# A change to a kernel

A Trainium2 kernel in raw Bass. Each change is traced through the code before it is run; then its result is given, and at the end why.

## The inputs

From the reference program:

~~~python
D_MODEL = 2048
BATCH = 1
SEQ = 256
DEPTH = 1
DEC_BATCH = 8
DEC_SEQ = 4
PAST_LEN = 2048
PAGE_SIZE = 128
D_MIX = D_MODEL
D_RG = D_MIX // 2
D_SC = D_MIX - D_RG
RG_HEADS = 16
RG_HEAD_DIM = D_RG // RG_HEADS
RG_CONV_W = 4
RG_C = 8.0
SC_GROUPS = 16
SC_CONV_W = 3
D_IN = 2 * D_RG + 3 * D_SC
N_MEM = 256
XA_HEADS = 4
XA_HEAD_DIM = D_MODEL // XA_HEADS
N_GROUPS = 4
EXPERTS_PER_GROUP = 4
N_EXPERTS = N_GROUPS * EXPERTS_PER_GROUP
TOP_K = 2
D_FF = D_MODEL // 4
EPS = 1e-6
kernel_name = "hymba_rglru_shortconv_memxattn_hmoe_step"
~~~

## The kernel

This version passes the check below. Parts that the changes do not touch are left out, as marked.

~~~python
import math
from contextlib import ExitStack
import numpy as np
import concourse.bass as bass
from concourse import mybir
ALU = mybir.AluOpType
ACT = mybir.ActivationFunctionType
AX = mybir.AxisListType
F32 = mybir.dt.float32
I32 = mybir.dt.int32
P = 128
D = 2048
DB = D // P
TP = 256
NB, ST = 8, 4
T = TP + NB * ST
RG = D // 2
# ... lines 18 to 20 left out
NH = 4
HB = DB // NH
NG, EG = 4, 4
NE = NG * EG
TOP_K = 2
# ... lines 26 to 33 left out
SLOTS = 8
TW = 512
KT = 4
C = 64
NJ = 2 * -(-((TOP_K * T + NE * (C - 1)) // C) // 2)
# ... lines 39 to 44 left out
    ROWS[_n] = _r
    _r += _c
# ... lines 47 to 53 stand in the diff
    TILE[_n] = _t
    _t += _c
UNIT, _u = {}, 0
for _n, _c in (("x", 3), ("mem", 2), ("pack", 1), ("x_stat", 1), ("mem_stat", 1), ("w_in", 8), ("gates", 2),
# ... lines 58 to 70 stand in the diff
    def __init__(self, sem):
        self.sem, self.n, self.i, self.per = sem, 0, None, 0
    def tick(self, ins, by=1):
        ins.then_inc(self.sem, by)
# ... lines 75 to 80 left out
        self.i, self.per, self.start = i, per, self.n
# ... lines 82 to 88 left out
def build(nc, a, o):
    ctx = ExitStack()
    with ctx:
        def sb(name, shape, dt=F32):
            return ctx.enter_context(nc.sbuf_tensor(name, shape, dt))
        def sem(name):
            return ctx.enter_context(nc.semaphore(name))
        ring = sb("ring", [P, SLOTS, KT * TW])
        xT = sb("xT", [P, DB, T])
        hT = sb("hT", [P, DB, T])
        mT = sb("mT", [P, DB, NM])
        kv_stage = sb("kv_stage", [P, 2, 2, TW])
        vec = sb("vec", [P, GB, NROWS])
        ident = sb("ident", [P, P])
        mean_d = sb("mean_d", [P, 32])
        mean_g = sb("mean_g", [P, 32])
        ones = sb("ones", [P, P])
        rstd = sb("rstd", [P, 2, T])
        small = sb("small", [P, 8, GB])
        consts = sb("consts", [P, 8])
        states = sb("states", [P, GB, NSTATE])
# ... lines 110 to 115 stand in the diff
        seq_mask = sb("seq_mask", [P, NB])
        loops = sb("loops", [1, 1], I32)
        A = sb("A", [P, 17100])
        def cut(at, *shape):
            n = math.prod(shape)
            v = A[:, at:at + n]
            if len(shape) == 2:
                v = v.rearrange("p (a b) -> p a b", b=shape[1])
            if len(shape) == 3:
                v = v.rearrange("p (a b c) -> p a b c", b=shape[1], c=shape[2])
            return v, at + n
        x_nat, at = cut(0, 3, D)
        mem_nat, at = cut(at, 2, D)
        pack, at = cut(at, RG)
        mem_sq, at = cut(at, DB, NM)
        rgx, at = cut(0, GB, XP)
        gelu, at = cut(at, GB, T)
        scb, at = cut(at, GB, T)
        usc, at = cut(at, GB, UP)
        xc, at = cut(at, GB, XO)
        HG = GB // 2
        gr, at = cut(at, HG, XO)
        gi, at = cut(at, HG, XO)
        ge, at = cut(at, HG, XO)
        gE, at = cut(at, HG, XO)
# ... lines 141 to 145 left out
        qT, at = cut(0, DB, T)
        kT, at = cut(at, DB, NM)
        pr, at = cut(at, 2 * NH, NM)
        pT, at = cut(at, 2, NH * TP)
        st, at = cut(at, 4, 2 * NH)
        o_nat, at = cut(at, TW)
        A_all, A = A, mT[:, :, :].rearrange("p a b -> p (a b)")
        lg, at = cut(0, 3, NG + NE)
        gt, at = cut(at, 3, 20 * 4)
        same_logit, at = cut(at, NG + NE)
        gate16, at = cut(at, 3, NE)
        mask16, at = cut(at, 3, NE)
# ... lines 158 to 166 stand in the diff
        silu, at = cut(at, TW)
        act_nat, at = cut(at, TW)
# ... lines 169 to 181 stand in the diff
        tile_used = sem("tile_used")
        unit_done = sem("unit_done")
        half_free = [sem("half0_free"), sem("half1_free")]
        x_loaded, mem_loaded, pack_loaded, wbd_loaded, wr_loaded = map(
            sem, ("x_loaded", "mem_loaded", "pack_loaded", "wbd_loaded", "wr_loaded"))
        consts_set, wbd_zeroed, wr_zeroed = map(sem, ("consts_set", "wbd_zeroed", "wr_zeroed"))
        partial_ready = sem("partial_ready")
        dve_step, pool_step = sem("dve_step"), sem("pool_step")
        squares_ready = sem("squares_ready")
        mem_sq_ready = sem("mem_sq_ready")
        h_ready = sem("h_ready")
# ... lines 193 to 195 left out
        clamp_ready, exp_ready, mult_in_ready, mult_ready, scanned = map(
            sem, ("clamp_ready", "exp_ready", "mult_in_ready", "mult_ready", "scanned"))
        kv_stored = [sem("kv_stored0"), sem("kv_stored1")]
        states_ready, states_stored = sem("states_ready"), sem("states_stored")
        max_ready, probs_scaled = sem("max_ready"), sem("probs_scaled")
# ... lines 201 to 206 stand in the diff
            return UNIT[("gates", "gates_b")[h]] + n
        def gain(name, b):
            return vec[:, b % GB, ROWS[name] + b // GB:ROWS[name] + b // GB + 1]
        def plus(n, i, per):
            return n if i is None else n + i * per
        def start_unit(pe, u, i=None, per=0):
            if u >= 2:
                pe.wait_ge(half_free[u % 2], plus(2 * (u // 2), i, per))
        def read_out(eng, u, i=None, per=0):
            eng.wait_ge(half_free[u % 2], plus(2 * (u // 2) + 2, i, per))
        def after_event(eng, e, i=None, per=0):
            eng.wait_ge(unit_done, plus(e + 1, i, per))
        def after_tile(eng, t, i=None, per=0):
            eng.wait_ge(tile_used, plus(t + 1, i, per))
        def bank(u, b):
            return ps[:, 4 * (u % 2) + b, :]
        def half(u, n=T, banks=4):
            return ps[:, 4 * (u % 2):4 * (u % 2) + banks, 0:n]
# ... lines 225 to 227 left out
            return x.rearrange("p (b k) n -> p b k n", k=4)
        def wait_tile(pe, t, i=None, per=8):
# ... lines 230 to 243 stand in the diff
        block = ctx.enter_context(nc.Block())
        @block.sync
        def _(sp):
            sp.dma_start(x_nat[:, 0:2, :], a["x_prompt"][0].rearrange("(c p) d -> p c d", p=P)).then_inc(x_loaded, 16)
            sp.dma_start(x_nat[0:NB * ST, 2, :], a["x_sample"].rearrange("b t d -> (b t) d")).then_inc(x_loaded, 16)
            for name, rows in (("norm_mix", 2), ("norm_xattn", 2), ("norm_mem", 2), ("norm_moe", 2), ("rg_conv_w", CW),
# ... lines 250 to 252 left out
                src = a[name]
                if name == "norm_final":
                    src = src.rearrange("(r c) -> r c", c=RG)
                elif name.startswith("norm") and rows == 2:
                    src = src[0].rearrange("(r c) -> r c", c=RG)
# ... lines 258 to 273 left out
            def load_tile(t, dst, src, i=None, per=8):
                if t >= SLOTS:
                    v = t - SLOTS + 1
                    sp.wait_ge(tile_used, v if i is None else v + i * per)
                sp.dma_start(dst, src).then_inc(ring_loaded[t % SLOTS], 16)
# ... lines 279 to 310 left out
            sp.wait_ge(kv_stored[0], 16 * 4)
            sp.wait_ge(kv_stored[1], 16 * 4)
            prompt_tiles(t + 4 * NB - 4, 0)
# ... lines 314 to 341 stand in the diff
                    sp.dma_start(o["y_sample"].rearrange("b t d -> (b t) d"), y_nat[0:NB * ST, 2, :]
                                 ).then_inc(y_stored, 16)
            sp.wait_ge(y_stored, 16 * 3)
        @block.gpsimd
        def _(pool):
# ... lines 347 to 358 left out
            nc.gpsimd.affine_select(out=before[:, :], in_=ones[:, :], compare_op=ALU.is_gt, fill=0.0, base=0,
                                    pattern=[[1, P]], channel_multiplier=-1).then_inc(consts_set, 1)
            nc.gpsimd.iota(place_iota[:, :, :], pattern=[[0, 2], [1, C]], base=0, channel_multiplier=0,
                           allow_small_or_imprecise_dtypes=True).then_inc(consts_set, 1)
            nc.gpsimd.affine_select(out=seq_select[:, :], in_=ones[:, 0:NH * NB], compare_op=ALU.is_gt, fill=0.0, base=1,
                                    pattern=[[-ST, NH * NB]], channel_multiplier=1).then_inc(consts_set, 1)
# ... lines 365 to 370 stand in the diff
                    pool.dma_start(mem_out[n][:, :, g * TW:(g + 1) * TW], kv_stage[:, g % 2, :, :]
# ... lines 372 to 374 left out
            def out_rows(name, r0, n):
                dst = o[name][0]
                if len(dst.shape) == 3:
                    dst = dst.rearrange("b r c -> (b r) c")
# ... lines 379 to 387 left out
        def _(pe):
# ... lines 389 to 405 left out
            def stat(name, parts, squares, partial, i=None, per=0, groups=True):
                u = UNIT[name]
                start_unit(pe, u, i, per)
                for b, (w, sq, blocks, n) in enumerate(parts):
                    for k in blocks:
                        if groups and k % 4 == 0:
                            pe.wait_ge(squares, partial[0] + k // 4 + 1)
                        elif k == 0:
                            pe.wait_ge(squares, partial[0])
                        c = 32 * (k % 4)
                        m = mm(bank(u, b)[c:c + 32, 0:n], w[:, :], sq[:, k, :], start=(k < blocks[0] + 4),
                               stop=(k > blocks[-1] - 4))
                m.then_inc(unit_done, 1)
                pe.wait_ge(partial_ready, partial[1])
                for b, (w, sq, blocks, n) in enumerate(parts):
                    m = mm(bank(u, 2 + b)[:, 0:n], ones[:, :], rstd[:, partial[2] + b, 0:n], start=True, stop=True)
                m.then_inc(unit_done, 1)
# ... lines 423 to 565 left out
            m.then_inc(unit_done, 1)
            u = UNIT["logits"]
# ... lines 568 to 690 stand in the diff
                    m = nc.tensor.transpose(bank(u, b // 4)[0:rows, b % 4 * P:(b % 4 + 1) * P],
                                            hT[:, b, c * P:c * P + rows], ident[:, :])
                m.then_inc(unit_done, 1)
        @block.scalar
        def _(act):
            fn, copy = nc.scalar.activation, nc.scalar.copy
# ... lines 697 to 748 left out
            for n, name in enumerate(("w_k", "w_v")):
# ... lines 750 to 753 left out
                for g in range(4):
# ... lines 755 to 758 left out
                    copy(kv_stage[:, g % 2, :, :], half(u, TW, 2)).then_inc(half_free[u % 2], 2)
            u = UNIT["states"]
            after_event(act, EVENT["states"])
            act.wait_ge(kv_stored[0], 16 * 4)
# ... lines 763 to 771 stand in the diff
            for g in range(4):
                u = UNIT["w_q"] + g
                after_tile(act, TILE["w_q"] + 4 * g + 3)
                copy(qT[:, 4 * g:4 * g + 4, :], half(u)).then_inc(half_free[u % 2], 2)
# ... lines 776 to 793 left out
            for c in range(2):
                act.wait_ge(max_ready, NB + 1 + c)
                for h in range(NH):
                    n = NH * c + h
                    m = fn(pr[:, n, :], bank(u + c, h // 2)[:, h % 2 * NM:(h % 2 + 1) * NM], ACT.Exp,
                           bias=st[:, 1, n:n + 1], scale=SCALE, accum_out=st[:, 2, n:n + 1])
# ... lines 800 to 858 stand in the diff
                u = UNIT["y"] + c
                after_event(act, EVENT["y"] + c, n_loops, PE_EVENTS)
# ... lines 861 to 863 left out
        def _(dve):
            step = Count(dve_step)
            v = nc.vector
            tt, ts, stt = v.tensor_tensor, v.tensor_scalar, v.scalar_tensor_tensor
            def then(ins):
                step.tick(ins)
                dve.wait_ge(dve_step, step.value())
# ... lines 871 to 879 left out
            stt(out=small[:, 0, :], in0=lam, scalar=-1.0, in1=lam, op0=ALU.mult, op1=ALU.max).then_inc(lam_in, 1)
            def partial(name, count, banks, at=0, n=T, i=None):
                u = UNIT[name]
# ... lines 883 to 889 stand in the diff
                            op0=ALU.mult, op1=ALU.mult)
# ... lines 891 to 1097 left out
            def first_max(x, top, onehot, tmp):
                then(v.tensor_reduce(top, x, AX.X, ALU.max))
                then(tt(tmp, x, over(top, 4), ALU.is_equal))
                then(tt(tmp, tmp, w4.unsqueeze(1).broadcast_to([P, 3, 4]), ALU.mult))
# ... lines 1102 to 1119 stand in the diff
            tt(G(3), lg[:, :, 0:NG], over(G(0, 1), 4), ALU.subtract).then_inc(gate_in, 1)
            by_expert = gt[:, :, 4 * 5:4 * 9].rearrange("p c (g j) -> p c g j", g=NG)
# ... lines 1122 to 1131 left out
            tt(G(16, 1), G(13, 1), G(10, 1), ALU.subtract).then_inc(gate_in, 1)
            dve.wait_ge(gate_exp, 2)
            then(tt(G(2), G(11), G(14), ALU.add))
# ... lines 1135 to 1143 stand in the diff
            then(tt(G(11), G(11), over(G(18, 1), 4), ALU.mult))
            then(tt(G(18, 1), G(18, 1), G(17, 1), ALU.mult))
# ... lines 1146 to 1155 left out
                        op0=ALU.add, op1=ALU.mult)
            then(m)
# ... lines 1158 to 1184 stand in the diff
                for s in range(2):
                    if isinstance(p, int) and p == 0 and s == 0:
                        first = job_first[:, 0:1]
                        cols = lambda x: x[:, :, 0:1]
                    else:
                        g = p * 2 + s
                        e = dve.value_load(expert_of[0:1, bass.ds(g, 1)], min_val=0, max_val=NE - 1)
                        first = job_first[:, bass.ds(g, 1)]
                        cols = lambda x: x[:, :, bass.ds(e, 1)]
                    v.tensor_copy(job_gate[:, :, s:s + 1], cols(gate16))
                    then(ts(shifted[:, s, 0:3], cols(posm).rearrange("p c o -> p (c o)"), first, None, ALU.subtract))
# ... lines 1196 to 1245 stand in the diff
            step.leave_dynamic(n_loops)
            pair(n_loops, True)
            partial("final_stat", 6, 1, i=n_loops)
            apply_norm("norm_final", UNIT["final_stat"], xT, hT, range(DB), rstd[:, 0, :], T, h_ready, n_loops)
            for c in range(3):
                rows = P if c < 2 else NB * ST
# ... lines 1252 to 1280 left out
~~~

## The check

Each version is built for the chip and then run in the instruction-level simulator with its race detector on. The run must end, and the outputs must be finite and agree with the reference within bounds. A version can fail by a data race, a semaphore race, a deadlock, NaN or inf, wrong values, a read of memory that it has not written, or a refusal by the build. The simulator fills memory that was never written with NaN and refuses most reads of bytes that still belong to an earlier tile.

## Change 1, to the kernel above

~~~diff
--- before.py
+++ after.py
@@ -47,7 +47,8 @@
 NROWS = _r
 S_CONV, S_H, S_SC = 0, (1 + NB) * (CW - 1), (1 + NB) * CW
 NSTATE = S_SC + (1 + NB) * (SW - 1)
-PU, PE_EVENTS = 12, 9
+PE_EVENTS, MOE_SLOTS = 7, 12
+NX = NJ - NE
 TILE, _t = {}, 0
 for _n, _c in (("w_in", 32), ("w_last", 8), ("w_k", 16), ("w_v", 16), ("w_out", 16), ("w_q", 16), ("keys_0", 2),
                ("attention", 4 * NB), ("prompt_v", 2), ("w_o", 16), ("moe", 24)):
@@ -58,13 +59,13 @@
                ("w_last", 2), ("gates_b", 2),
                ("w_k", 4), ("mix_stat", 1), ("w_v", 4), ("states", 1), ("w_out", 4), ("xattn_stat", 1), ("w_q", 4),
                ("keys_0", 2), ("sample", 5 * NB), ("prompt", 7), ("w_o", 4), ("moe_stat", 1), ("router", 1), ("logits", 1), ("h_tok", 3),
-               ("places", 1), ("moe", 12), ("final_stat", 1), ("y", 3)):
+               ("places", 1), ("final_stat", 1), ("y", 3)):
     UNIT[_n] = _u
     _u += _c
 EVENT, _e = {}, 0
 for _n, _c in (("x", 3), ("mem", 2), ("pack", 1), ("x_stat", 2), ("mem_stat", 2), ("gates", 4), ("mix_stat", 2),
                ("states", 1), ("xattn_stat", 2), ("sample", 2 * NB), ("prompt", 6), ("moe_stat", 2), ("router", 1), ("logits", 1),
-               ("h_tok", 3), ("places", 1), ("moe", 9), ("final_stat", 2), ("y", 3)):
+               ("h_tok", 3), ("places", 1), ("pick_0", 1), ("moe", 6), ("final_stat", 2), ("y", 3)):
     EVENT[_n] = _e
     _e += _c
 class Count:
@@ -110,6 +111,7 @@
         wr = sb("wr", [P, DB, 32])
         rbias = sb("rbias", [P, NG + NE])
         before = sb("before", [P, P])
+        before_rep = sb("before_rep", [P, P])
         place_iota = sb("place_iota", [P, 2, C])
         expert_of = sb("expert_of", [1, NJ], I32)
         seq_select = sb("seq_select", [P, NH * NB])
@@ -158,9 +160,9 @@
         posm, at = cut(at, 3, NE)
         w4, at = cut(at, 4)
         tab, at = cut(at, 6, NE)
-        cmp, at = cut(at, NJ, NE)
-        jt, at = cut(at, 6, NJ)
-        job_first = jt[:, 5, :]
+        cmp, at = cut(at, NX, NE)
+        jt, at = cut(at, 5, NX)
+        job_first, at = cut(at, NJ)
         shifted, at = cut(at, 2, 4)
         job_gate, at = cut(at, 3, 2)
         place_gate, at = cut(at, 2)
@@ -169,13 +171,18 @@
         actT, at = cut(at, 2, KT, C)
         assert at <= DB * NM
         A = A_all
-        h_tok, at = cut(0, 3, D)
+        h_tok, at = cut(0, 2, D)
+        h_sam, at = cut(at, TW)
         pick, at = cut(at, 3, 2 * C)
         spread, at = cut(at, T)
-        x_pair, at = cut(at, D)
         xe, at = cut(at, DB, 2 * C)
         y_pair, at = cut(at, D)
+        more_slots, at = cut(at, 3, KT * TW)
+        assert at <= 17100
+        h_rep = xe
         y_nat = ring[:, 0:3, :]
+        moe_slots = [ring[:, (TILE["moe"] + n) % SLOTS, :] for n in range(SLOTS)] + [more_slots[:, n, :] for n in range(3)]
+        moe_slots.append(kv_stage[:, :, :, :].rearrange("p a b c -> p (a b c)"))
         states_nat = kv_stage[:, :, :, :].rearrange("p a b c -> p (a b c)")[:, 0:RG]
         ps = ctx.enter_context(nc.psum_tensor("ps", [P, 8, 512], F32))
         ring_loaded = [sem(f"ring_loaded{s}") for s in range(SLOTS)]
@@ -201,6 +208,10 @@
         gate_in, gate_exp, mask_ready, jobs_ready = map(sem, ("gate_in", "gate_exp", "mask_ready", "jobs_ready"))
         pick_ready, silu_ready = sem("pick_ready"), sem("silu_ready")
         y_stored = sem("y_stored")
+        moe_loaded = [sem(f"moe_loaded{n}") for n in range(MOE_SLOTS)]
+        h_rep_ready = sem("h_rep_ready")
+        place_out, act_out, product_out, low_banks_out, high_banks_out = map(
+            sem, ("place_out", "act_out", "product_out", "low_banks_out", "high_banks_out"))
         def G(n, w=4):
             return gt[:, :, 4 * n:4 * n + w]
         def gates_unit(h, n):
@@ -230,14 +241,18 @@
             pe.wait_ge(ring_loaded[t % SLOTS], plus(16 * (t // SLOTS + 1), i, 16 * per // SLOTS))
         def tile_of(t):
             return ring[:, t % SLOTS, :].rearrange("p (k n) -> p k n", k=KT)
+        def moe_tile(m):
+            return moe_slots[m % MOE_SLOTS]
+        def wait_moe_tile(pe, m, i=None):
+            pe.wait_ge(moe_loaded[m % MOE_SLOTS], plus(16 * (m // MOE_SLOTS + 1), i, 32))
         def sample_cols(x, lead, per):
             return x.rearrange("p (b t) -> p b t", t=lead + ST)[:, :, lead + ST - per:]
         def tiles_of(w):
             return w.rearrange("(g k p) m -> g p k m", k=KT, p=P)
         w_in, w_out, w_q, w_k, w_v, w_o = (tiles_of(a[n][0]) for n in (
             "w_in", "w_out", "xa_w_q", "xa_w_k", "xa_w_v", "xa_w_o"))
-        e_gate = a["expert_w_gate"][0].rearrange("e (g k p) f -> e g p k f", k=KT, p=P)
-        e_up = a["expert_w_up"][0].rearrange("e (g k p) f -> e g p k f", k=KT, p=P)
+        e_gate = a["expert_w_gate"][0].rearrange("e (p g k) f -> e g p k f", k=KT, p=P)
+        e_up = a["expert_w_up"][0].rearrange("e (p g k) f -> e g p k f", k=KT, p=P)
         e_down = a["expert_w_down"][0].rearrange("e (k p) m -> e p k m", p=P)
         cache = [a[n][0].rearrange("b (c p) h d -> b c p (h d)", p=P) for n in ("cache_mem_k", "cache_mem_v")]
         mem_out = [o[n][0].rearrange("b (c p) h d -> p (b c) (h d)", p=P) for n in ("p_mem_k", "p_mem_v")]
@@ -314,28 +329,40 @@
             cache_tiles(t + 4 * NB - 2, 1, NB - 1)
             prompt_tiles(TILE["prompt_v"], 1)
             load_matrix("w_o", w_o, 2)
-            def branch_tiles(e, t, i=None):
+            def moe_load(m, src, i=None):
+                if m >= MOE_SLOTS:
+                    sp.wait_ge(tile_used, plus(TILE["moe"] + m - MOE_SLOTS + 1, i, 24))
+                elif m < SLOTS:
+                    sp.wait_ge(tile_used, TILE["moe"] - SLOTS + m + 1)
+                else:
+                    sp.wait_ge(tile_used, TILE["w_o"])
+                    if m == MOE_SLOTS - 1:
+                        sp.wait_ge(states_stored, 16 * 6)
+                sp.dma_start(moe_tile(m), src).then_inc(moe_loaded[m % MOE_SLOTS], 16)
+            def branch_tiles(e, m, tiles, i=None):
+                for j in tiles:
+                    src = (e_gate, e_up)[j % 2][bass.ds(e, 1), j // 2].rearrange("o p k f -> (o p) (k f)")
+                    moe_load(m + j, src, i)
+            def down_tiles(experts, m, i=None):
                 for j in range(8):
-                    src = (e_gate, e_up)[j % 2][bass.ds(e, 1), j // 2].rearrange("o p k f -> (o p) k f")
-                    load_tile(t + j, tile_of(t + j), src, i, per=24)
-            branch_tiles(0, TILE["moe"])
+                    moe_load(m + j, e_down[bass.ds(experts[j % 2], 1), :, j // 2].rearrange("o p m -> (o p) m"), i)
+            branch_tiles(0, 0, range(8))
+            branch_tiles(1, 8, range(4))
             sp.wait_ge(jobs_ready, 2)
-            def pair_of_jobs(i, last):
-                t = TILE["moe"] + 8
-                experts = [sp.value_load(expert_of[0:1, bass.ds(i * 2 + n, 1)], min_val=0, max_val=NE - 1)
-                           for n in range(2 if last else 3)]
-                branch_tiles(experts[1], t, i)
-                for j in range(8):
-                    src = e_down[bass.ds(experts[j % 2], 1), :, :, j // 2 * TW:(j // 2 + 1) * TW]
-                    load_tile(t + 8 + j, tile_of(t + 8 + j), src.rearrange("o p k f -> (o p) k f"), i, per=24)
-                if not last:
-                    branch_tiles(experts[2], t + 16, i)
+            def expert(g):
+                return sp.value_load(expert_of[0:1, bass.ds(g, 1)], min_val=0, max_val=NE - 1)
             n_loops = sp.value_load(loops[0:1, 0:1], min_val=NE // 2 - 1, max_val=NJ // 2 - 1)
             with sp.Fori(0, n_loops) as i:
-                pair_of_jobs(i, False)
-            pair_of_jobs(n_loops, True)
-            for c in range(3):
-                read_out(sp, UNIT["y"] + c, n_loops, PU)
+                experts = [expert(i * 2 + n) for n in range(4)]
+                branch_tiles(experts[1], 8, range(4, 8), i)
+                down_tiles(experts, 16, i)
+                branch_tiles(experts[2], 24, range(8), i)
+                branch_tiles(experts[3], 32, range(4), i)
+            experts = [expert(n_loops * 2 + n) for n in range(2)]
+            branch_tiles(experts[1], 8, range(4, 8), n_loops)
+            down_tiles(experts, 16, n_loops)
+            for c in range(3):
+                read_out(sp, UNIT["y"] + c)
                 if c < 2:
                     sp.dma_start(o["y_prompt"][0, c * P:(c + 1) * P, :], y_nat[:, c, :]).then_inc(y_stored, 16)
                 else:
@@ -365,6 +392,9 @@
             pool.wait_ge(consts_set, 9)
             nc.gpsimd.affine_select(out=seq_select[:, :], in_=seq_select[:, :], compare_op=ALU.is_gt, fill=0.0, base=ST,
                                     pattern=[[ST, NH * NB]], channel_multiplier=-1).then_inc(consts_set, 1)
+            nc.gpsimd.tensor_copy(before_rep[0:NB * ST, :].rearrange("p (r t) -> p r t", r=4),
+                                  before[0:NB * ST, 0:NB * ST].unsqueeze(1).broadcast_to([NB * ST, 4, NB * ST])
+                                  ).then_inc(consts_set, 1)
             for n, name in enumerate(("w_k", "w_v")):
                 for g in range(4):
                     read_out(pool, UNIT[name] + g)
@@ -568,123 +598,130 @@
             start_unit(pe, u)
             read_out(pe, u - 1)
             for c in range(3):
-                rows = P if c < 2 else NB * ST
-                m = mm(bank(u, c)[0:rows, 0:NG + NE], rstd[:, 0, c * P:c * P + rows], same_logit[:, :], start=True, stop=True)
+                own = rstd[:, 0, c * P:(c + 1) * P] if c < 2 else rstd[:, 1, 0:P]
+                m = mm(bank(u, c)[:, 0:NG + NE], own, same_logit[:, :], start=True, stop=True)
             m.then_inc(unit_done, 1)
             for c in range(3):
-                rows = P if c < 2 else NB * ST
                 u = UNIT["h_tok"] + c
                 start_unit(pe, u)
+                if c == 2:
+                    pe.wait_ge(h_rep_ready, 1)
                 for b in range(DB):
-                    m = nc.tensor.transpose(bank(u, b // 4)[0:rows, b % 4 * P:(b % 4 + 1) * P],
-                                            hT[:, b, c * P:c * P + rows], ident[:, :])
+                    own = hT[:, b, c * P:(c + 1) * P] if c < 2 else h_rep[:, b, :]
+                    m = nc.tensor.transpose(bank(u, b // 4)[:, b % 4 * P:(b % 4 + 1) * P], own, ident[:, :])
                 m.then_inc(unit_done, 1)
             u = UNIT["places"]
             start_unit(pe, u)
-            pe.wait_ge(consts_set, 10)
+            pe.wait_ge(consts_set, 11)
             pe.wait_ge(mask_ready, 1)
+            own_rows = (P, P, NB * ST)
             for c in range(3):
                 for k in range(c + 1):
-                    mm(bank(u, c)[:, 0:NE], before[:, :] if k == c else ones[:, :], mask16[:, k, :],
-                       start=(k == 0), stop=(k == c))
+                    n = own_rows[k]
+                    earlier = ones[0:n, :] if k < c else before[:, :] if c < 2 else before_rep[0:n, :]
+                    mm(bank(u, c)[:, 0:NE], earlier, mask16[0:n, k, :], start=(k == 0), stop=(k == c))
             for k in range(3):
-                m = mm(bank(u, 3)[:, 0:NE], ones[:, :], mask16[:, k, :], start=(k == 0), stop=(k == 2))
+                n = own_rows[k]
+                m = mm(bank(u, 3)[:, 0:NE], ones[0:n, :], mask16[0:n, k, :], start=(k == 0), stop=(k == 2))
             m.then_inc(unit_done, 1)
-            def pick_unit(u, i):
-                start_unit(pe, u, i, PU)
-                for b in range(4):
-                    for c in range(3):
-                        rows = P if c < 2 else NB * ST
-                        m = mm(bank(u, b), pick[0:rows, c, :], h_tok[0:rows, c, TW * b:TW * (b + 1)],
-                               start=(c == 0), stop=(c == 2))
+            def gather(blocks):
+                for b in blocks:
+                    for c in range(2):
+                        mm(ps[:, b // 4, b % 4 * P:(b % 4 + 1) * P], h_tok[:, c, b * P:(b + 1) * P], pick[:, c, :],
+                           start=(b % 4 == 0 and c == 0), stop=False, skip_group_check=True)
+            def gather_samples():
+                for j in range(4):
+                    for r in range(4):
+                        own = slice(32 * r, 32 * r + NB * ST)
+                        m = mm(ps[:, r, j * P:(j + 1) * P], h_sam[own, j * P:(j + 1) * P], pick[own, 2, :],
+                               start=False, stop=True, skip_group_check=True)
                 m.then_inc(unit_done, 1)
-            def place_unit(u, i):
-                start_unit(pe, u, i, PU)
-                for c in range(3):
-                    rows = P if c < 2 else NB * ST
-                    mm(bank(u, 0)[:, 0:2], pick[0:rows, c, :], job_gate[0:rows, c, :], start=(c == 0), stop=(c == 2))
-                for c in range(3):
-                    rows = P if c < 2 else NB * ST
-                    m = nc.tensor.transpose(bank(u, 1)[:, c * P:c * P + rows], pick[0:rows, c, :], ident[0:rows, 0:rows])
-                m.then_inc(unit_done, 1)
-            def turn_unit(u, picked, i):
-                start_unit(pe, u, i, PU)
-                read_out(pe, picked, i, PU)
-                for b in range(DB):
-                    m = nc.tensor.transpose(bank(u, b // 4)[:, b % 4 * P:(b % 4 + 1) * P], x_pair[:, b * P:(b + 1) * P],
-                                            ident[:, :])
-                m.then_inc(unit_done, 1)
-            def branch_unit(u, s, t, i):
-                start_unit(pe, u, i, PU)
+            ACT_BANK, BRANCH_BANK, GATE_BANK, SPREAD_BANK = 4, 5, 6, 7
+            def branch(s, t, i):
                 for g in range(4):
-                    wait_tile(pe, t + 2 * g, i, 24)
-                    wait_tile(pe, t + 2 * g + 1, i, 24)
+                    wait_moe_tile(pe, t + 2 * g, i)
+                    wait_moe_tile(pe, t + 2 * g + 1, i)
                     for k in range(KT):
                         b = KT * g + k
                         for n in range(2):
-                            m = mm(bank(u, 0)[C * n:C * n + C, :], xe[:, b, C * s:C * s + C], tile_of(t + 2 * g + n)[:, k, :],
+                            m = mm(ps[C * n:C * n + C, BRANCH_BANK, :], xe[:, b, C * s:C * s + C],
+                                   moe_tile(t + 2 * g + n).rearrange("p (k n) -> p k n", k=KT)[:, k, :],
                                    start=(b == 0), stop=(b == DB - 1))
                     m.then_inc(tile_used, 2)
-            def act_unit(u, branches, i):
-                start_unit(pe, u, i, PU)
-                read_out(pe, branches, i, PU)
+            def place():
+                for c in range(3):
+                    n = own_rows[c]
+                    mm(ps[:, GATE_BANK, 0:2], pick[0:n, c, :], job_gate[0:n, c, :], start=(c == 0), stop=(c == 2))
+                for c in range(3):
+                    n = own_rows[c]
+                    nc.tensor.transpose(ps[:, SPREAD_BANK, c * P:c * P + n], pick[0:n, c, :], ident[0:n, 0:n])
+            def turn_act():
                 for k in range(KT):
-                    m = mm(bank(u, 0)[:, k * C:(k + 1) * C], act_nat[0:C, k * P:(k + 1) * P], ident[0:C, 0:C],
+                    m = mm(ps[:, ACT_BANK, k * C:(k + 1) * C], act_nat[0:C, k * P:(k + 1) * P], ident[0:C, 0:C],
                            start=True, stop=True)
                 m.then_inc(unit_done, 1)
+            def scatter_bank(q):
+                return 4 * ((q + 1) % 2)
             def pair(i, last):
-                u, t = UNIT["moe"] + 4, TILE["moe"] + 8
-                uA1, uD, uS = (u + 2, u + 3, u + 4) if last else (u + 3, u + 4, u + 6)
-                act_unit(u, u - 2, i)
-                branch_unit(u + 1, 1, t, i)
+                place()
+                pe.wait_ge(product_out, plus(1, i, 2))
+                turn_act()
+                branch(1, 8, i)
                 if not last:
-                    pe.wait_ge(pick_ready, i + 2)
-                    pick_unit(u + 2, i)
-                act_unit(uA1, u + 1, i)
-                start_unit(pe, uD, i, PU)
-                read_out(pe, u, i, PU)
-                read_out(pe, uA1, i, PU)
-                for b in range(4):
-                    wait_tile(pe, t + 8 + 2 * b, i, 24)
-                    wait_tile(pe, t + 9 + 2 * b, i, 24)
-                    for k in range(KT):
+                    pe.wait_ge(pick_ready, plus(2, i, 1))
+                    pe.wait_ge(low_banks_out, plus(2, i, 4))
+                    gather(range(0, 6))
+                pe.wait_ge(product_out, plus(2, i, 2))
+                pe.wait_ge(act_out, plus(1, i, 2))
+                turn_act()
+                if not last:
+                    gather(range(6, 10))
+                pe.wait_ge(act_out, plus(2, i, 2))
+                pe.wait_ge(place_out, plus(1, i, 1))
+                for k in range(KT):
+                    for s in range(2):
+                        wait_moe_tile(pe, 16 + 2 * k + s, i)
+                    for b in range(4):
                         for s in range(2):
-                            m = mm(bank(uD, b)[C * s:C * s + C, :], actT[:, s, k, :], tile_of(t + 8 + 2 * b + s)[:, k, :],
-                                   start=(k == 0), stop=(k == KT - 1))
+                            m = mm(ps[C * s:C * s + C, 4 + b, :], actT[:, s, k, :],
+                                   moe_tile(16 + 2 * k + s)[:, b * TW:(b + 1) * TW], start=(k == 0), stop=(k == KT - 1))
                     m.then_inc(tile_used, 2)
                 if not last:
-                    turn_unit(u + 5, u + 2, i)
-                read_out(pe, uD, i, PU)
+                    gather(range(10, DB))
+                    gather_samples()
                 for q in range(4):
-                    start_unit(pe, uS + q, i, PU)
+                    if q % 2 == 0:
+                        pe.wait_ge(high_banks_out, plus(2 + q // 2, i, 4))
+                    else:
+                        pe.wait_ge(low_banks_out, plus((2 if last else 4) + q // 2, i, 4))
                     for b in range(4):
                         j = 4 * q + b
-                        m = mm(bank(uS + q, b)[:, 0:T], y_pair[:, j * P:(j + 1) * P], spread[:, :], start=True, stop=True)
+                        m = mm(ps[:, scatter_bank(q) + b, 0:T], y_pair[:, j * P:(j + 1) * P], spread[:, :],
+                               start=True, stop=True)
                     m.then_inc(unit_done, 1)
                 if not last:
-                    read_out(pe, u + 5, i, PU)
-                    branch_unit(u + 10, 0, t + 16, i)
-                    place_unit(u + 11, i)
+                    pe.wait_ge(high_banks_out, plus(4, i, 4))
+                    branch(0, 24, i)
             for c in range(3):
                 read_out(pe, UNIT["h_tok"] + c)
+            read_out(pe, UNIT["places"])
             pe.wait_ge(jobs_ready, 2)
             n_loops = pe.value_load(loops[0:1, 0:1], min_val=NE // 2 - 1, max_val=NJ // 2 - 1)
             pe.wait_ge(pick_ready, 1)
-            u = UNIT["moe"]
-            pick_unit(u, None)
-            turn_unit(u + 1, u, None)
-            read_out(pe, u + 1)
-            branch_unit(u + 2, 0, TILE["moe"], None)
-            place_unit(u + 3, None)
-            read_out(pe, u + 3)
+            gather(range(DB))
+            gather_samples()
+            pe.wait_ge(low_banks_out, 2)
+            branch(0, 0, None)
             with pe.Fori(0, n_loops) as i:
                 pair(i, False)
             pair(n_loops, True)
-            stat("final_stat", [(mean_d, hT, range(DB), T)], squares_ready, (10, 6, 0), n_loops, PU)
+            pe.wait_ge(low_banks_out, plus(4, n_loops, 4))
+            pe.wait_ge(high_banks_out, plus(4, n_loops, 4))
+            stat("final_stat", [(mean_d, hT, range(DB), T)], squares_ready, (10, 6, 0))
             for c in range(3):
                 rows = P if c < 2 else NB * ST
                 u = UNIT["y"] + c
-                start_unit(pe, u, n_loops, PU)
+                start_unit(pe, u)
                 for b in range(DB):
                     if c == 0 and b % 4 == 0:
                         pe.wait_ge(h_ready, 4 * 4 + b // 4 + 1)
@@ -763,9 +800,9 @@
             act.wait_ge(kv_stored[1], 16 * 4)
             copy(states_nat[0:NSTATE, :].rearrange("p (a b) -> p a b", a=2), half(u, 512, 2)[0:NSTATE]
                  ).then_inc(half_free[u % 2], 2)
-            def squares(first, dst, i=None):
+            def squares(first, dst):
                 for g in range(4):
-                    read_out(act, first + g, i, PU)
+                    read_out(act, first + g)
                     fn(dst[:, 4 * g:4 * g + 4, :], xT[:, 4 * g:4 * g + 4, :], ACT.Square).then_inc(squares_ready, 1)
             squares(UNIT["w_out"], sq_res)
             root("xattn_stat", rstd[:, 0, :], bank(UNIT["xattn_stat"], 2)[:, 0:T])
@@ -800,59 +837,56 @@
                 m.then_inc(half_free[(u + c) % 2], 2)
             squares(UNIT["w_o"], sq_res)
             root("moe_stat", rstd[:, 0, :], bank(UNIT["moe_stat"], 2)[:, 0:T])
+            act.wait_ge(h_ready, 4 * 4)
+            copy(h_rep[:, :, :].rearrange("p b (r t) -> p b r t", r=4),
+                 hT[:, :, TP:T].unsqueeze(2).broadcast_to([P, DB, 4, NB * ST])).then_inc(h_rep_ready, 1)
             act.wait_ge(gate_in, 1)
             fn(G(4), G(3), ACT.Exp).then_inc(gate_exp, 1)
             act.wait_ge(gate_in, 2)
             fn(G(17, 1), G(16, 1), ACT.Exp).then_inc(gate_exp, 1)
             for c in range(3):
-                rows = P if c < 2 else NB * ST
                 u = UNIT["h_tok"] + c
                 after_event(act, EVENT["h_tok"] + c)
-                copy(h_tok[0:rows, c, :].rearrange("p (a b) -> p a b", a=4), half(u, 512)[0:rows]
-                     ).then_inc(half_free[u % 2], 2)
+                h = ps[:, 4 * (u % 2):4 * (u % 2) + 4, :].rearrange("p a b -> p (a b)").rearrange("p (q b) -> p b q", b=DB)
+                if c < 2:
+                    m = copy(h_tok[:, c, :].rearrange("p (b q) -> p b q", b=DB), h)
+                else:
+                    for r in range(4):
+                        own = slice(32 * r, 32 * r + NB * ST)
+                        m = copy(h_sam[own, :].rearrange("p (b q) -> p b q", b=4), h[own, 4 * r:4 * r + 4, :])
+                m.then_inc(half_free[u % 2], 2)
             act.wait_ge(jobs_ready, 2)
             n_loops = act.value_load(loops[0:1, 0:1], min_val=NE // 2 - 1, max_val=NJ // 2 - 1)
-            def halves(dst, u, banks):
-                b = banks[0]
-                return (dst.rearrange("p (a b) -> p a b", a=4)[:, b:b + 2, :],
-                        ps[:, 4 * (u % 2) + b:4 * (u % 2) + b + 2, :])
-            def picked(u, e, i):
+            def lower(dst, first):
+                return dst.rearrange("p (a b) -> p a b", a=4)[:, 0:2, :], ps[:, first:first + 2, :]
+            def picked(e, i):
                 after_event(act, e, i, PE_EVENTS)
-                copy(*halves(x_pair, u, (0, 1))).then_inc(half_free[u % 2], 1)
-            def turned(u, e, i):
-                after_event(act, e, i, PE_EVENTS)
-                copy(*halves(xe[:, :, :].rearrange("p b c -> p (b c)"), u, (0, 1))).then_inc(half_free[u % 2], 1)
-            def gate_branch(u, t, i):
-                after_tile(act, t + 7, i, 24)
-                fn(silu[0:C, :], bank(u, 0)[0:C, :], ACT.Silu).then_inc(silu_ready, 1)
-            def places(u, e, i):
+                copy(*lower(xe[:, :, :].rearrange("p b c -> p (b c)"), 0)).then_inc(low_banks_out, 1)
+            def gate_branch(t, i):
+                after_tile(act, TILE["moe"] + t + 7, i, 24)
+                fn(silu[0:C, :], ps[0:C, 5, :], ACT.Silu).then_inc(silu_ready, 1)
+            def pair(i, last):
+                e = EVENT["moe"]
                 after_event(act, e, i, PE_EVENTS)
                 for s in range(2):
-                    copy(place_gate[C * s:C * s + C, 0:1], bank(u, 0)[C * s:C * s + C, s:s + 1])
-                copy(spread[:, :], bank(u, 1)[:, 0:T]).then_inc(half_free[u % 2], 2)
-            def pair(i, last):
-                u, t, e = UNIT["moe"] + 4, TILE["moe"] + 8, EVENT["moe"] + 3
-                gate_branch(u + 1, t, i)
+                    copy(place_gate[C * s:C * s + C, 0:1], ps[C * s:C * s + C, 6, s:s + 1])
+                copy(spread[:, :], ps[:, 7, 0:T]).then_inc(place_out, 1)
+                gate_branch(8, i)
+                after_tile(act, TILE["moe"] + 16 + 7, i, 24)
+                act.wait_ge(place_out, plus(1, i, 1))
+                dst, src = lower(y_pair, 4)
+                fn(dst, src, ACT.Copy, scale=place_gate[:, 0:1]).then_inc(high_banks_out, 1)
                 if not last:
-                    picked(u + 2, e + 1, i)
-                uD = u + (3 if last else 4)
-                after_tile(act, t + 15, i, 24)
-                dst, src = halves(y_pair, uD, (0, 1))
-                read_out(act, UNIT["moe"] + 3, i, PU)
-                fn(dst, src, ACT.Copy, scale=place_gate[:, 0:1]).then_inc(half_free[uD % 2], 1)
-                if not last:
-                    turned(u + 5, e + 3, i)
-                    gate_branch(u + 10, t + 16, i)
-                    places(u + 11, e + 8, i)
-            u, e = UNIT["moe"], EVENT["moe"]
-            picked(u, e, None)
-            turned(u + 1, e + 1, None)
-            gate_branch(u + 2, TILE["moe"], None)
-            places(u + 3, e + 2, None)
+                    picked(e + 2, i)
+                    gate_branch(24, i)
+            picked(EVENT["pick_0"], None)
+            gate_branch(0, None)
             with act.Fori(0, n_loops) as i:
                 pair(i, False)
             pair(n_loops, True)
-            squares(UNIT["final_stat"] - 4, hT, n_loops)
+            for g in range(4):
+                act.wait_ge((high_banks_out, low_banks_out)[g % 2], plus(3 + g // 2, n_loops, 4))
+                fn(hT[:, 4 * g:4 * g + 4, :], xT[:, 4 * g:4 * g + 4, :], ACT.Square).then_inc(squares_ready, 1)
             root("final_stat", rstd[:, 0, :], bank(UNIT["final_stat"], 2)[:, 0:T], n_loops)
             for c in range(3):
                 rows = P if c < 2 else NB * ST
@@ -883,7 +917,7 @@
                 after_event(dve, EVENT[name], i, PE_EVENTS)
                 v.tensor_copy(rstd[:, at:at + banks, 0:n], half(u, n, banks)).then_inc(partial_ready, 1)
             def apply_norm(name, u, src, dst, blocks, rs, n, ready=None, i=None):
-                read_out(dve, u, i, PU)
+                read_out(dve, u)
                 then(v.reciprocal(rs, rs))
                 for b in blocks:
                     m = stt(out=dst[:, b, 0:n], in0=src[:, b, 0:n], scalar=gain(name, b % (2 * GB)), in1=rs,
@@ -1102,18 +1136,20 @@
                 then(v.tensor_reduce(G(15, 1), tmp, AX.X, ALU.max))
                 then(tt(onehot, tmp, over(G(15, 1), 4), ALU.is_equal))
             for n in range(4):
-                v.memset(w4[:, n:n + 1], 4.0 - n)
-            then(v.memset(lg[:, :, :], 0.0))
+                m = v.memset(w4[:, n:n + 1], 4.0 - n)
+            then(m)
+            v.memset(job_first[:, 0:NE], 0.0)
             dve.wait_ge(wr_loaded, 16 * 4)
             then(v.tensor_reduce(same_logit, ident[:, :].rearrange("p (j e) -> p e j", j=4)[:, 0:NG + NE, :], AX.X, ALU.add))
             u = UNIT["router"]
             after_event(dve, EVENT["router"])
-            v.tensor_copy(rstd[:, 0, :], bank(u, 0)[:, 0:T]).then_inc(half_free[u % 2], 2)
+            v.tensor_copy(rstd[:, 1, 0:P].rearrange("p (r t) -> p r t", r=4),
+                          bank(u, 0)[:, TP:T].unsqueeze(1).broadcast_to([P, 4, NB * ST])).then_inc(half_free[u % 2], 1)
+            v.tensor_copy(rstd[:, 0, :], bank(u, 0)[:, 0:T]).then_inc(half_free[u % 2], 1)
             u = UNIT["logits"]
             after_event(dve, EVENT["logits"])
             for c in range(3):
-                rows = P if c < 2 else NB * ST
-                m = tt(lg[0:rows, c, :], bank(u, c)[0:rows, 0:NG + NE], rbias[0:rows, :], ALU.add)
+                m = tt(lg[:, c, :], bank(u, c)[:, 0:NG + NE], rbias[:, :], ALU.add)
             m.then_inc(half_free[u % 2], 2)
             read_out(dve, u)
             first_max(lg[:, :, 0:NG], G(0, 1), G(1), G(2))
@@ -1135,9 +1171,7 @@
             for c in range(3):
                 m = tt(mask16[:, c, :].rearrange("p (g j) -> p g j", g=NG), G(1)[:, c].unsqueeze(2).broadcast_to([P, NG, EG]),
                        G(2)[:, c].unsqueeze(1).broadcast_to([P, NG, EG]), ALU.mult)
-            then(m)
-            v.memset(mask16[NB * ST:64, 2, :], 0.0)
-            v.memset(mask16[64:P, 2, :], 0.0).then_inc(mask_ready, 1)
+            m.then_inc(mask_ready, 1)
             then(v.tensor_reduce(G(18, 1), G(4), AX.X, ALU.add))
             then(stt(out=G(18, 1), in0=G(17, 1), scalar=1.0, in1=G(18, 1), op0=ALU.add, op1=ALU.mult))
             then(v.reciprocal(G(18, 1), G(18, 1)))
@@ -1158,27 +1192,28 @@
             v.tensor_copy(tab[:, 0, :], bank(u, 3)[:, 0:NE]).then_inc(half_free[u % 2], 2)
             ts(posm[:, :, :], posm[:, :, :], -4.0 * NOWHERE, None, ALU.add)
             read_out(dve, u)
-            counts, jobs, ends, onesr = (tab[:, n, :] for n in range(4))
+            counts, extra, ends, onesr = (tab[:, n, :] for n in range(4))
             v.memset(onesr, 1.0)
-            then(ts(jobs, counts, float(C), 1.0, ALU.is_gt, ALU.add))
+            then(ts(extra, counts, float(C), None, ALU.is_gt))
             for n in range(2, -(-T // C)):
-                then(stt(out=jobs, in0=counts, scalar=float(C * n), in1=jobs, op0=ALU.is_gt, op1=ALU.add))
-            then(v.tensor_tensor_scan(ends, onesr, jobs, 0.0, ALU.mult, ALU.add))
+                then(stt(out=extra, in0=counts, scalar=float(C * n), in1=extra, op0=ALU.is_gt, op1=ALU.add))
+            then(v.tensor_tensor_scan(ends, onesr, extra, 0.0, ALU.mult, ALU.add))
             dve.wait_ge(consts_set, 10)
-            iota_g = place_iota[:, 0, 0:NJ]
-            over_e = ends.unsqueeze(1).broadcast_to([P, NJ, NE])
-            then(tt(cmp[:, :, :], over_e, iota_g.unsqueeze(2).broadcast_to([P, NJ, NE]), ALU.is_le))
+            iota_g = place_iota[:, 0, 0:NX]
+            then(ts(jt[:, 4, 0:NX // 2], iota_g[:, 0:NX // 2], 2.0, ends[:, NE - 1:NE], ALU.mult, ALU.is_lt))
+            then(v.tensor_reduce(jt[:, 3, 0:1], jt[:, 4, 0:NX // 2], AX.X, ALU.add))
+            ts(loops[0:1, 0:1], jt[0:1, 3, 0:1], float(NE // 2 - 1), None, ALU.add).then_inc(jobs_ready, 1)
+            over_e = ends.unsqueeze(1).broadcast_to([P, NX, NE])
+            then(tt(cmp[:, :, :], over_e, iota_g.unsqueeze(2).broadcast_to([P, NX, NE]), ALU.is_le))
             then(v.tensor_reduce(jt[:, 0, :], cmp[:, :, :], AX.X, ALU.add))
-            then(tt(cmp[:, :, :], cmp[:, :, :], jobs.unsqueeze(1).broadcast_to([P, NJ, NE]), ALU.mult))
+            then(tt(cmp[:, :, :], cmp[:, :, :], extra.unsqueeze(1).broadcast_to([P, NX, NE]), ALU.mult))
             then(v.tensor_reduce(jt[:, 1, :], cmp[:, :, :], AX.X, ALU.add))
-            then(tt(jt[:, 2, :], iota_g, jt[:, 1, :], ALU.subtract))
+            then(stt(out=jt[:, 2, :], in0=iota_g, scalar=1.0, in1=jt[:, 1, :], op0=ALU.add, op1=ALU.subtract))
             then(ts(jt[:, 3, :], jt[:, 0, :], float(NE), float(NOWHERE), ALU.is_ge, ALU.mult))
-            then(stt(out=job_first, in0=jt[:, 2, :], scalar=float(C), in1=jt[:, 3, :], op0=ALU.mult, op1=ALU.add))
+            then(stt(out=job_first[:, NE:NJ], in0=jt[:, 2, :], scalar=float(C), in1=jt[:, 3, :], op0=ALU.mult, op1=ALU.add))
             then(ts(jt[:, 0, :], jt[:, 0, :], float(NE - 1), None, ALU.min))
-            v.tensor_copy(expert_of[0:1, :], jt[0:1, 0, :]).then_inc(jobs_ready, 1)
-            then(ts(jt[:, 2, 0:NJ // 2], iota_g[:, 0:NJ // 2], 2.0, ends[:, NE - 1:NE], ALU.mult, ALU.is_lt))
-            then(v.tensor_reduce(jt[:, 4, 0:1], jt[:, 2, 1:NJ // 2], AX.X, ALU.add))
-            v.tensor_copy(loops[0:1, 0:1], jt[0:1, 4, 0:1]).then_inc(jobs_ready, 1)
+            v.tensor_copy(expert_of[0:1, 0:NE], place_iota[0:1, 0, 0:NE])
+            v.tensor_copy(expert_of[0:1, NE:NJ], jt[0:1, 0, :]).then_inc(jobs_ready, 1)
             dve.wait_ge(jobs_ready, 2)
             n_loops = dve.value_load(loops[0:1, 0:1], min_val=NE // 2 - 1, max_val=NJ // 2 - 1)
             def make_picks(p):
@@ -1196,50 +1231,42 @@
                     for c in range(3):
                         m = ts(pick[:, c, C * s:C * s + C], place_iota[:, 0, :], shifted[:, s, c:c + 1], None, ALU.is_equal)
                 m.then_inc(pick_ready, 1)
-            def upper(dst, u):
-                return dst.rearrange("p (a b) -> p a b", a=4)[:, 2:4, :], ps[:, 4 * (u % 2) + 2:4 * (u % 2) + 4, :]
-            def picked(u, e, i):
+            def upper(dst, first):
+                return dst.rearrange("p (a b) -> p a b", a=4)[:, 2:4, :], ps[:, first + 2:first + 4, :]
+            def picked(e, i):
                 after_event(dve, e, i, PE_EVENTS)
-                v.tensor_copy(*upper(x_pair, u)).then_inc(half_free[u % 2], 1)
-            def turned(u, e, i):
+                v.tensor_copy(*upper(xe[:, :, :].rearrange("p b c -> p (b c)"), 0)).then_inc(low_banks_out, 1)
+            def turned_act(s, e, i):
                 after_event(dve, e, i, PE_EVENTS)
-                v.tensor_copy(*upper(xe[:, :, :].rearrange("p b c -> p (b c)"), u)).then_inc(half_free[u % 2], 1)
-            def act_out(u, s, e, i):
-                after_event(dve, e, i, PE_EVENTS)
-                v.tensor_copy(actT[:, s, :, :].rearrange("p k c -> p (k c)"), bank(u, 0)[:, 0:KT * C]
-                              ).then_inc(half_free[u % 2], 2)
-            def product(u, t, n, i):
-                after_tile(dve, t + 7, i, 24)
+                v.tensor_copy(actT[:, s, :, :].rearrange("p k c -> p (k c)"), ps[:, 4, 0:KT * C]).then_inc(act_out, 1)
+            def product(t, n, i):
+                after_tile(dve, TILE["moe"] + t + 7, i, 24)
                 dve.wait_ge(silu_ready, plus(n, i, 2))
-                tt(act_nat[0:C, :], silu[0:C, :], bank(u, 0)[C:2 * C, :], ALU.mult).then_inc(half_free[u % 2], 2)
+                tt(act_nat[0:C, :], silu[0:C, :], ps[C:2 * C, 5, :], ALU.mult).then_inc(product_out, 1)
             def pair(i, last):
-                u, t, e = UNIT["moe"] + 4, TILE["moe"] + 8, EVENT["moe"] + 3
+                e = EVENT["moe"]
+                turned_act(0, e, i)
                 if not last:
-                    after_event(dve, e - 1, i, PE_EVENTS)
                     make_picks(i + 1)
-                act_out(u, 0, e, i)
-                product(u + 1, t, 2, i)
+                product(8, 2, i)
+                turned_act(1, e + 1, i)
+                after_tile(dve, TILE["moe"] + 16 + 7, i, 24)
+                dve.wait_ge(place_out, plus(1, i, 1))
+                dst, src = upper(y_pair, 4)
+                ts(dst, src, place_gate[:, 0:1], None, ALU.mult).then_inc(high_banks_out, 1)
                 if not last:
-                    picked(u + 2, e + 1, i)
-                uA1, uD, uS, eA1, eS = (u + 2, u + 3, u + 4, e + 1, e + 2) if last else (u + 3, u + 4, u + 6, e + 2, e + 4)
-                act_out(uA1, 1, eA1, i)
-                after_tile(dve, t + 15, i, 24)
-                read_out(dve, UNIT["moe"] + 3, i, PU)
-                dst, src = upper(y_pair, uD)
-                ts(dst, src, place_gate[:, 0:1], None, ALU.mult).then_inc(half_free[uD % 2], 1)
-                if not last:
-                    turned(u + 5, e + 3, i)
+                    picked(e + 2, i)
+                eS = e + (2 if last else 3)
                 for q in range(4):
                     after_event(dve, eS + q, i, PE_EVENTS)
+                    first = 4 * ((q + 1) % 2)
                     x = xT[:, 4 * q:4 * q + 4, :]
-                    tt(x, x, half(uS + q), ALU.add).then_inc(half_free[(uS + q) % 2], 2)
+                    tt(x, x, ps[:, first:first + 4, 0:T], ALU.add).then_inc((high_banks_out, low_banks_out)[q % 2], 1)
                 if not last:
-                    product(u + 10, t + 16, 3, i)
+                    product(24, 3, i)
             make_picks(0)
-            u, e = UNIT["moe"], EVENT["moe"]
-            picked(u, e, None)
-            turned(u + 1, e + 1, None)
-            product(u + 2, TILE["moe"], 1, None)
+            picked(EVENT["pick_0"], None)
+            product(0, 1, None)
             with dve.Fori(0, n_loops) as i:
                 step.enter(i, 2)
                 pair(i, False)
~~~

### Trace

1. Hunks in order.
 - Constants: PU removed, PE_EVENTS 9→7, MOE_SLOTS=12, NX=NJ-NE. UNIT loses "moe"; EVENT gets pick_0 (1) and moe (6).
 - SBUF: before_rep; cmp and jt shrink, job_first is its own NJ columns; h_tok has 2 chunks, h_sam added, x_pair removed, more_slots added, h_rep aliases xe; moe_slots has 12 entries.
 - Semaphores: moe_loaded[12], h_rep_ready, place_out, act_out, product_out, low_banks_out, high_banks_out.
 - SP: new weight layout and loads. Pool: before_rep copy. PE: logits, h_tok, places, gather, branch, place, down, scatter. ACT and DVE: matching readers; new job table.

2. Sizes. T=256+32=288. NJ=2·ceil(((576+16·63)//64)/2)=2·ceil(24/2)=24, so NX=8. A: h_tok 4096, h_sam 512 → 4608, pick 384 → 4992, spread 288 → 5280, xe 2048 → 7328, y_pair 2048 → 9376, more_slots 6144 → 15520, under 17100. The mT area loses cmp columns 24·16→8·16 and jt 144→40, and gains 24 for job_first, so it shrinks. SBUF grows by 512 bytes per partition for before_rep. In f32 columns: ring 16384, xT and hT 4608 each, mT 4096, kv_stage 2048, A 17100, sum 48844, or 195376 bytes. The usable size is about 208 KiB=212992, leaving 17616 bytes for vec, ident, ones, rstd 576, wr 512 and others. Several shapes are left out, so the total cannot be formed; growth is 512 bytes.

3. Does the ring hand over correctly? TILE["moe"]=32+8+16·4+2+32+2+16=156, so TILE["moe"]%8=4. moe_slots 0..7 are ring slots 4..7,0..3. Load m<8 waits tile_used ≥ 148+m+1, the previous occupant of that slot. more_slots m=8..10 wait tile_used ≥ TILE["w_o"]=140: everything before w_o is consumed. m=11 is kv_stage and waits states_stored 96.

4. Do more_slots overwrite live A data? They occupy 9376..15520. The attention layout: qT 16·288=4608, kT 4096 → 8704, pr 8·256=2048 → 10752, pT 2·1024=2048 → 12800, st 32 → 12832, o_nat 512 → 13344. PE finishing all tiles below 140 includes prompt_v matmuls, which read pT. Are pr, st and o_nat still in use after tile 140? Prompt attention multiplies probabilities by V after transposing pr into pT; the sample o_nat precedes prompt_v. sq_res is among left-out lines 141 to 166 or so; if squares for w_o are written there, they could meet more_slots. The printed cut list after mem_sq: rgx.. gE, then lines 141-145 left out. sq_res's placement is unseen, and its 4608 columns could fit at 0..4608 or elsewhere. Nothing printed decides this.

5. xe alias h_rep lies at 5280..7328. ACT writes h_rep after h_ready ≥16, which is the moe norm's DVE output. At that time attention kT is dead, since w_o stats are complete. h_tok 0..4096 was already written after events in the passing code. PE waits h_rep_ready before h_tok unit 2. The ACT picked copy to xe follows pick_0, which PE issues after reading h_rep, and DVE's does too. Is h_ready 16 the moe norm? The passing y stage waits 4·4+b//4+1=17.. for the final norm, so the four norms before it give 16. This closes.

6. Token ordering for chunk 2. router copy: rstd[:,1,0:128] gets four replicas of the 32 sample columns, so logits chunk 2 fills 128 rows with replicas. `read_out(pe, u - 1)` needs both increments of 1, and they are separate: total 2, equal to the old count. rstd[:,1] has earlier users, moe_stat partials at banks=1, so unit 0 only. lg now has all 128 rows written, so the removed memset of lg columns is safe. Gate16 and mask rows 32..127 are replicas; counts use only n=32 rows. places chunk 2: before_rep[0:32, r·32+t]=before[k,t], so ranks replicate. before is written by Pool earlier, and Pool waits consts_set 9 before the tensor_copy; seq_select's in-place op is the tenth and before_rep the eleventh. PE waits 11. Does DVE wait only 10? Before `iota_g` it reads place_iota, an earlier increment. Pool waited for 9 before issuing ops ten and eleven.

7. Is DVE's wait at 10 a semaphore race? Both ops are on Pool, and "completion" is joined over the cores for each instruction; the code already relies on counted ticks of successive Pool instructions (9 after several `then_inc(consts_set, 1)`). DVE's wait on 10 before `iota_g` needs only data already covered by 9. The increments of these two Pool compute instructions arrive in sequence. Other waits on values below 11 are by nature met in the same order. It closes.

8. Banks on PE. UNIT parity: places is now followed by final_stat directly. Old "moe" had 12 units, even, so parity of final_stat is unchanged, and half_free counts are self-consistent: units between were removed together. Sum: 3+2+1+1+1+8+2 and left-out lines prevent an absolute parity, but u%2 is computed. PE waits read_out for h_tok 0..2 and places before gather. Final stat: start_unit waits places' predecessor; PE waits low ≥4+4n, high ≥4+4n.

9. Low banks counts. Initial picked: ACT and DVE 1 each → 2. Each pair non-last: scatter q=1,3 gives 2, picked gives 2: total 4. High per pair: y_pair 2, scatter q=0,2 gives 2: total 4. Pair i gather(0..6) waits low ≥2+4i: all previous readers. Scatter q=0 uses scatter_bank 4: wait high ≥2+4i, the y_pair copies. q=1 bank 0: wait low 4+4i, picked copies. q=2: high 3+4i, after q=0 add. q=3: low 5+4i. Branch 0 next: high 4+4i. Last: q=1 low 2+4n, q=3 low 3+4n. Consistent. At the end low = 2+4n+2 = 4+4n and high = 4+4n.

10. Two engines increment low_banks_out to 2+4i+2: the threshold takes both, then DVE alone does q. Can ACT's final squares meet high ≥3+4n for g=0? That is high after y_pair (2) plus q=0 add: right. g=1 low 3+4n: 2+4n plus q=1. Good. squares write hT: its last readers, the h_tok transposes, are past.

11. Place and act. place() in pair i writes banks 6, 7: previous readers are high 4+4(i-1) waited before branch(0). In the first pair, places read_out covers them. place reads pick and job_gate written by DVE make_picks(i); PE waited pick_ready. make_picks(i+1) on DVE follows turned_act(0), whose event (moe+0) completes after place() in PE order. Gather with pick i+1 waits pick_ready i+2. gather at ACT_BANK? It uses banks 0..3 only; 128·4 columns fit. start flag only on b%4==0, c==0; gather(range(0,6)) opens banks 0 and 1, (6,10) covers banks 1 and 2, fine. has_written: the first start clears the bank, later blocks overwrite then accumulate, as the Trainium skill's PSUM page allows for disjoint columns. gather_samples accumulates with start False over written bits.

12. Row tiles in gather_samples: K=32 at partitions 32r, output bank r. The Trainium skill's PSUM page warns about different row tiles into one bank at once. Here each r writes its own bank r, and revisits keep the same row tile; that is deliberate. But a bank's last K=128 gather is followed by a row-tile matmul in the same bank: a full-row matmul occupies all row groups, so cannot run beside it. Mapping: block b=4r+j of xe. h_sam[32r.., j·128..] must hold block 4r+j: copy h[own, 4r:4r+4, :]. pick rows 32r of chunk 2 are replicas. Good.

13. Feature permutation. h view "p (q b) -> p b q": block b holds features q·16+b. Weights "(p g k)": partition p, block g·4+k: feature 16p+4g+k. Matches. The rearrange of `ps` p a b merged is contiguous; the copy destination is 3-D. h_tok norm layout untouched.

14. Down tiles: m=16+j, e_down[e,:,j//2] gives [p, 2048] for k=j//2, expert j%2. PE waits 16+2k+s and reads columns b·512. Slot indices 24 per loop, 24%12=0; moe_loaded per loop 32. tile_used per loop 8+8+8=24. Reload waits: m=16 waits TILE+5 (value from m=4's tile; ticks by 2 cover tiles 4,5 at 6). Branch(1) tile 8+: slots 8..11,0..3; loading j=4..7 is m=12..15 waiting TILE+1..4. Fine. First tiles: m=8..11 in loop i: branch_tiles(experts[3],32) waits tile 20+1.. of that loop. moe_loaded for m=32: 16·(2+1)=48+32i; next branch(1,8,i+1): 16+32=48. Matches. Expert[3] read when i=n_loops-1: index 2n+1 ≤23. Fine. The prologue loads experts 0 and 1: the job table starts 0..15.

15. jobs table: expert with n jobs has extra n-1; job_first for extras = (j - sum of previous extras+1)·64. loops= NE/2-1 + #(2j<ends): j in 0..3, so up to 11. jobs_ready: first increment at loops, second at expert_of; all wait 2. expert_of[0:16] is ticked by a later DVE write, same engine in order. Empty experts pick nothing: zero outputs. Max extras ≤8: total extras are bounded by (576−16)/64=8. Good. `then(ts(jt[:,3,:]...))` rewrites jt[:,3,0:1] after loops read it; the WAR is covered by the waits of the `then` steps between.

16. make_picks's `p==0,s==0` branch uses job_first[:,0:1], memset; the memset has later then steps behind it. place_gate: ACT writes it, then increments place_out on the following spread copy; DVE waits place_out. ACT scale reads place_gate after wait 1+i. ACT rewriting it in pair i+1 waits event moe+0 of i+1, while DVE's read in pair i precedes high 2, waited by PE. silu single buffer: product_out 1+2i waited by PE before turn_act then branch, so bank 5 and silu are free. act_nat: product(8) follows turned_act(0). actT rewritten next pair after PE's later event. ACT_BANK second turn_act waits act_out 1+2i. Down writes bank 5 read by product(8): product_out 2+2i waited.

17. spread rewritten by ACT in i+1 after PE place event. y_pair ACT write waits tile 24 (down done, so earlier scatter done). xe: picked writes low/upper after event e+2, which follows branch(1). Events: turn 0, turn 1, gather 2, scatter 3..6 = 7; last: 0,1,2..5 = 6. EVENT matches. Is bank 5 read by the ACT silu covered? Product waits silu. The first pair's place bank 6 and ACT bank 5 differ.

18. y stage: y_nat is ring slots 0..2, freed by down tiles. half_free for final units: start_unit without loop offset, `after_event(act, EVENT["y"]+c, n_loops, PE_EVENTS)` consistent; EVENT moe 6 + 7n. y bank use: parity-only waits plus low and high waits. DVE's h_rep broadcast copies are 4-D [P,16,4,32], legal.

19. Nothing printed fails. The riskiest new accesses are the row-tiled sample accumulation, closed by one row group per bank, and more_slots over old A regions, closed by `sp.wait_ge(tile_used, TILE["w_o"])` except for the unseen sq_res placement. A pass is forecast.

Verdict before the run: it passes the check (chance of passing: 69 in 100).

### Result

The version passed the check.

## Why change 1 passed

A near version deadlocked:

~~~text
DeadlockException: Deadlock detected!
simulate(): machine quiescent with 11 timeline(s) still parked — deadlock:
  Core 0: PE waits for DVE, DVE waits for PE.
  The program has branches, so an instruction said to be still to come may never run.
  Core 0: PE is stuck at I-3319 (Matmult, kernel.py:451): partial_ready (Sem120) is 5 and must be >= 6. DVE I-4640 (TensorCopy, kernel.py:918) would add 1, but DVE is stuck at it.
  Core 0: DVE is stuck at I-4640 (TensorCopy, kernel.py:918): unit_done (Sem109) is 106 and must be >= 107. PE I-3319 (Matmult, kernel.py:451) would add 1, but PE is stuck at it; 3 more instructions would add to it.
[cut]
~~~

From that version to this one:

~~~diff
--- before.py
+++ after.py
@@ -66,5 +66,5 @@
 for _n, _c in (("x", 3), ("mem", 2), ("pack", 1), ("x_stat", 2), ("mem_stat", 2), ("gates", 4), ("mix_stat", 2),
                ("states", 1), ("xattn_stat", 2), ("sample", 2 * NB), ("prompt", 6), ("moe_stat", 2), ("router", 1), ("logits", 1),
-               ("h_tok", 3), ("places", 1), ("pick_0", 1), ("moe", 7), ("final_stat", 2), ("y", 3)):
+               ("h_tok", 3), ("places", 1), ("pick_0", 1), ("moe", 6), ("final_stat", 2), ("y", 3)):
     EVENT[_n] = _e
     _e += _c
~~~

The tightest place is the bookkeeping of `unit_done`. The rule is in the code: `after_event` waits for `plus(e + 1, i, per)`, so `EVENT` must count exactly the PE ticks before each event.

A non-last pair ticks 7 times: two `turn_act`, one `gather_samples`, four scatter units. This equals `PE_EVENTS` 7. The last pair skips the gather and ticks 6. The line that holds this is `("moe", 6)`. `place()` and `branch` tick no `unit_done`.

Recounted, `EVENT["final_stat"]` is 56. The DVE copy in `partial` waits for 57 + 7·`n_loops`, which is 106 at 7 loops. That is the value PE has reached after its first `final_stat` tick.

With `("moe", 7)` the wait is 107. The message shows this: DVE stuck at I-4640 with `unit_done` 106, needing 107, and PE stuck at I-3319 with `partial_ready` 5, needing 6. PE's next tick comes only after that wait, so neither moves. Seven loops is inferred from 106.

The bank handover holds too. `low_banks_out` and `high_banks_out` each gain 4 per non-last pair, and both reach 4 + 4·`n_loops` before `final_stat`.

On a chip. No chip run of this version is shown, and a pass in the simulator leaves that open.

The trace in hindsight. The forecast was right. Step 17 decided it: 7 ticks per looped pair, 6 in the last.

False:
- Step 8, "left-out lines prevent an absolute parity": all unit counts are printed; `places` is unit 100, `final_stat` 101.
- Step 11, "places read_out covers them": `places` uses banks 0 to 3. Banks 6 and 7 were last read for `h_tok` unit 99, so `read_out(pe, UNIT["h_tok"] + c)` covers banks 6 and 7.
- Step 15, "(576−16)/64=8": that is 8.75 and assumes 16 non-empty experts. At least two are non-empty, giving 574/64, still at most 8.
- Step 18, "DVE's h_rep broadcast copies": the copy is ACT's.

Steps 2 and 4 rested on left-out lines. The build settles the space; the run met no fault from `sq_res`.

To carry over. When a change regroups the ticks of a looped pair with a shorter last pair, count the ticks of both forms: the loop stride must equal the first, and the table entry before the next event the second, plus any ticks ahead of the loop that have no entry of their own.
